# A change to a kernel

A Trainium2 kernel in Tile. Each change is traced through the code before it is run; then its result is given, and at the end why.

## The inputs

From the reference program:

~~~python
D_MODEL = 1024
BATCH = 1
SEQ = 512
DEPTH = 1
MLA_HEADS = 8
MLA_Q_LORA = 256
MLA_KV_LORA = 128
MLA_NOPE = 64
MLA_ROPE = 32
MLA_V = 64
MLA_QK = MLA_NOPE + MLA_ROPE
MLA_WIDTH = MLA_HEADS * MLA_V
ROPE_THETA = 10000.0
FOX_HEADS = 8
FOX_HEAD_DIM = 64
FOX_WIDTH = FOX_HEADS * FOX_HEAD_DIM
Q_BLOCK = 128
IN_SPLIT_SIZES = (MLA_Q_LORA, MLA_KV_LORA, MLA_ROPE, FOX_WIDTH, FOX_WIDTH, FOX_WIDTH, FOX_HEADS, D_MODEL, D_MODEL)
IN_COLS = MLA_Q_LORA + MLA_KV_LORA + MLA_ROPE + 3 * FOX_WIDTH + FOX_HEADS + 2 * D_MODEL
N_EXPERTS = 64
N_GROUPS = 8
TOPK_GROUPS = 4
TOP_K = 6
D_EXPERT = 256
D_SHARED = 256
ROUTED_SCALE = 2.5
EXPERT_BLOCK = 128
N_MOD = 6
NORM_EPS = 1e-6
NEG_INF = -1e30
HEAD_DIM = 64
H_NSA = 4
H_DIL = 6
H_SB = 6
DIL_PAIRS = ((128, 1), (512, 4), (2048, 16))
N_DIL_GROUPS = len(DIL_PAIRS)
H_PER_DIL = H_DIL // N_DIL_GROUPS
CMP_LEN = 32
CMP_STRIDE = 16
CMP_HIDDEN = 128
SEL_BLOCK = 64
SEL_TOPK = 16
WIN_NSA = 512
D_FF = 4 * D_MODEL
RMS_EPS = 1e-6
def setup_inputs(seed=0):
    out = dict(first_inputs(seed))
    for name, value in second_inputs(seed + 1).items():
        if name != "x":
            out[name + "_2"] = value
    return out
def setup_inputs(seed=0):
    import zlib
    import numpy as np
    out = dict(_drawn_inputs(seed))
    spreads = {}
    factors = {'g_mix_norm': 3.141,
     'g_q_lat': 8.0,
     'g_kv_lat': 6.682,
     'norm_mix_2': 4.624,
     'norm_mlp_2': 3.387,
     'qk_gain_nsa_2': 8.0,
     'qk_gain_dil_2': 8.0,
     'cmp_pe_2': 2.871}
    for name, (base, spread) in spreads.items():
        noise = np.random.default_rng([zlib.crc32(name.encode()), seed]).standard_normal(out[name].shape)
        drawn = base * np.exp(spread * noise) if base else spread * noise
        out[name] = jnp.asarray(drawn.astype(out[name].dtype))
    for name, factor in factors.items():
        out[name] = (out[name] * factor).astype(out[name].dtype)
    return out
~~~

## The kernel

This version passes the check below. Parts that the changes do not touch are left out, as marked.

~~~python
import math
from contextlib import ExitStack
import numpy as np
import concourse.bass as bass
import concourse.tile as tile
from concourse import mybir
from concourse.bass import ds
from concourse._compat import with_exitstack
F32 = mybir.dt.float32
F32R = mybir.dt.float32r
BF = mybir.dt.bfloat16
I32 = mybir.dt.int32
U32 = mybir.dt.uint32
AF = mybir.ActivationFunctionType
OP = mybir.AluOpType
AX = mybir.AxisListType
T, D, NCH = 512, 1024, 4
KC = D // 128
NEG = -1e30
EPS = 1e-6
def const_table():
    p = np.arange(128)
# ... lines 23 to 44 left out
    def __init__(self, hi, lo):
        self.hi, self.lo = hi, lo
class Kern:
    def __init__(self, ctx, tc, I, out):
        self.ctx, self.tc, self.nc, self.I, self.out = ctx, tc, tc.nc, I, out
        self.keep = ctx.enter_context(tc.tile_pool(name="keep", bufs=1))
        self.wp = ctx.enter_context(tc.tile_pool(name="wp", bufs=1))
        self.ps = ctx.enter_context(tc.tile_pool(name="ps", bufs=1, space=bass.MemoryType.PSUM))
    RAW, HALF = 2048, 1024
    NHI, NLO = 3, 3
    def raw(self, n):
        return self.rp.tile([128, self.RAW], F32, name="raw", bufs=self.nraw)[:, :n]
    def hilo(self, n):
        hi = self.wp.tile([128, self.HALF], F32R, name="whi", bufs=self.NHI)[:, :n]
        lo = self.wp.tile([128, self.HALF], F32R, name="wlo", bufs=self.NLO)[:, :n]
        return hi, lo
    def acc(self, name="acc"):
        return self.ps.tile([128, 512], F32, name=name, tag="acc", bufs=4)
    def sps(self, name="s"):
        return self.ps.tile([128, 512], F32, name=name, tag="s", bufs=2)
    def tps(self, name="t"):
        return self.ps.tile([128, 512], F32, name=name, tag="t", bufs=2)
    def split(self, src, hi, lo):
        self.nc.scalar.activation(hi, src, AF.Copy)
        self.nc.vector.tensor_tensor(lo, src, hi.bitcast(F32), op=OP.subtract)
    def order(self, a, b):
        self.tc.add_manual_dep(b.ins, a.ins.name, mybir.DependencyInfo(
            mybir.DependencyClass.NoSync, mybir.DependencyReason.DATA), reason="order")
    def load_w(self, w, c0, n, k0=0, nk=KC):
        r = self.raw(nk * n).rearrange("p (k n) -> p k n", n=n)
        self.nc.sync.dma_start(r, w.rearrange("(k p) n -> p k n", p=128)[:, k0:k0 + nk, c0:c0 + n])
        return r
    def split_w(self, r):
        _, nk, n = r.shape
        hi, lo = self.hilo(nk * n)
        hi = hi.rearrange("p (k n) -> p k n", n=n)
        lo = lo.rearrange("p (k n) -> p k n", n=n)
        self.split(r, hi, lo)
        return Split(hi, lo)
    def mm3(self, out, lh, ll, rh, rl, start, stop):
        mm = self.nc.tensor.matmul
        mm(out, lh, rh, start=start, stop=False)
        mm(out, lh, rl, start=False, stop=False)
        mm(out, ll, rh, start=False, stop=stop)
    def stream(self, w, c0, n, nk=KC, k0=0):
        r = self.load_w(w, c0, n, k0, nk)
        h = min(nk, self.HALF // n)
        parts = [self.split_w(r[:, j:j + h]) for j in range(0, nk, h)]
        class B:
            def hi(_, k, s):
                return parts[k // h].hi[:, k % h, s]
            def lo(_, k, s):
                return parts[k // h].lo[:, k % h, s]
        return B()
    def proj(self, out, wb, s, act, nk=KC, k0=0, nk_total=None):
        tot = nk_total or nk
        for k in range(nk):
            self.mm3(out, wb.hi(k, s), wb.lo(k, s), act.hi[:, k0 + k, :], act.lo[:, k0 + k, :],
                     start=(k0 + k == 0), stop=(k0 + k == tot - 1))
    def rowcast(self, dst, src_row):
        self.nc.sync.dma_start(dst, src_row.to_broadcast(dst.shape))
    def consts(self):
        nc, keep, I = self.nc, self.keep, self.I
        self.cst = keep.tile([128, 8], F32, name="cst")
        nc.sync.dma_start(self.cst, I["cst"][:, :8])
        with self.tc.tile_pool(name="cs", bufs=1) as tp:
            jp = tp.tile([128, 128], I32, name="jp")
            nc.gpsimd.iota(jp, pattern=[[1, 128]], base=0, channel_multiplier=-1)
            self.ident = keep.tile([128, 128], F32, name="ident")
            nc.vector.tensor_scalar(self.ident, jp[:, :128], 0.0, None, op0=OP.is_equal)
            self.identb = keep.tile([128, 128], BF, name="identb")
            nc.vector.tensor_copy(self.identb, self.ident)
            self.cmask = keep.tile([128, 128], BF, name="cmask")
            nc.vector.tensor_scalar(self.cmask, jp[:, :128], 0.0, NEG, op0=OP.is_gt, op1=OP.mult)
            self.before = keep.tile([128, 128], BF, name="before")
            nc.vector.tensor_scalar(self.before, jp[:, :128], 0.0, None, op0=OP.is_gt)
            self.onesb = keep.tile([128, 128], BF, name="onesb")
            nc.vector.memset(self.onesb, 1.0)
            self.ones = keep.tile([128, 128], F32, name="ones")
            nc.vector.memset(self.ones, 1.0)
        self.eps = keep.tile([128, 1], F32, name="eps")
        nc.vector.memset(self.eps, EPS)
        rows = self.keep.tile([96, 128], F32, name="rows")
        nc.vector.memset(rows, 0.0)
        self.col0 = {}
        at = 0
# ... lines 131 to 137 left out
        self.cols = keep.tile([128, 96], F32, name="cols")
        nc.vector.tensor_copy(self.cols, pc[:, :96])
        self.cond = keep.tile([128, 8], F32, name="cond")
        self.act_last = nc.scalar.activation(self.cond, self.cols[:, :8], AF.Silu)
    def col(self, name, j):
        return self.cols[:, self.col0[name] + j:self.col0[name] + j + 1]
    def mod_first(self, pool, between):
        nc, I = self.nc, self.I
        condb = pool.tile([128, KC, 32], F32, name="condb", tag="w2k", bufs=4)
        nc.vector.tensor_copy(condb, self.cond[:, :, None].to_broadcast([128, KC, 32]))
        row = pool.tile([1, 2048], F32, name="brow", tag="o3")
# ... lines 149 to 160 left out
        sm = pool.tile([128, 512], F32, name="msm", tag="w2k", bufs=4)
# ... lines 162 to 165 left out
        mc = pool.tile([128, 4, 4], F32, name="mc")
# ... lines 167 to 169 left out
        nc, I = self.nc, self.I
# ... lines 171 to 188 left out
    def rsqrt(self, y, ms, t):
        v = self.nc.vector
        v.tensor_scalar(y.bitcast(I32), ms.bitcast(I32), -0.5, 1597463007.0, op0=OP.mult, op1=OP.add)
        v.tensor_scalar(ms, ms, -0.5, None, op0=OP.mult)
        for _ in range(3):
            v.tensor_tensor(t, y, y, op=OP.mult)
            v.tensor_tensor(t, t, ms, op=OP.mult)
            v.scalar_tensor_tensor(y, t, 1.5, y, op0=OP.add, op1=OP.mult)
    def rstd(self, srcs, st, scr, width=D, after=None):
        nc, n = self.nc, len(srcs)
        for j, src in enumerate(srcs):
            d = nc.scalar.activation(scr(j), src, AF.Square, accum_out=st[:, j:j + 1])
            if after is not None:
                self.order(after, d)
        ms = st[:, 0:n]
        nc.vector.tensor_scalar(ms, ms, 1.0 / width, EPS, op0=OP.mult, op1=OP.add)
        self.rsqrt(st[:, 2 * n:3 * n], ms, st[:, n:2 * n])
        return [st[:, 2 * n + j:2 * n + j + 1] for j in range(n)]
    def softmax_p(self, wk, s_ps, n):
        nc = self.nc
        st = wk.tile([128, 4], F32, name="st", tag="st", bufs=12)
        nc.vector.tensor_reduce(st[:, 1:2], s_ps[:, :n], axis=AX.X, op=OP.max, negate=True)
        P = wk.tile([128, 512], F32, name="P", tag="P", bufs=4)
        nc.scalar.activation(P[:, :n], s_ps[:, :n], AF.Exp, bias=st[:, 1:2], accum_out=st[:, 2:3])
        nc.vector.reciprocal(st[:, 3:4], st[:, 2:3])
        return P, st
    def to_pt(self, P, PT, i):
        nc = self.nc
        t = self.tps()
        for kb in range(i + 1):
            nc.tensor.transpose(t[:, kb * 128:(kb + 1) * 128], P[:, kb * 128:(kb + 1) * 128], self.ident)
        dst = PT[:, :i + 1, i * 128:(i + 1) * 128]
        src = t[:, :(i + 1) * 128].rearrange("p (k q) -> p k q", q=128)
        nc.scalar.activation(dst, src, AF.Copy)
    def causal_pair(self, wk, qs, ks, vs, o):
        nc = self.nc
        PTs = []
        for hs in range(2):
            PT = wk.tile([128, 4, 512], F32, name="PT", tag="PT", bufs=2)
# ... lines 228 to 242 left out
    def rope_pos(self, pool):
        self.pos = pool.tile([128, 512], I32, name="ri", tag="w2k", bufs=4)
        self.rowcast(self.pos, self.I["positions"])
    def rope_tables(self, pool):
        nc, pi = self.nc, self.pos
        tab = pool.tile([128, 4, 512], F32, name="rope", tag="o2")
# ... lines 249 to 257 left out
        for name, off in (("cos", 0.25), ("sin", 0.0)):
            kk = pool.tile([128, 512], F32, name="kk", tag="w2k", bufs=4)
# ... lines 260 to 274 left out
    def phase_a(self):
        nc, tc, I = self.nc, self.tc, self.I
        self.modd = tc.dram_tile([4, D], F32, name="modd")
        right = ExitStack()
        self.rp, self.nraw = right.enter_context(tc.tile_pool(name="ar", bufs=1, side="right")), 3
        hp = right.enter_context(tc.tile_pool(name="ah", bufs=1, side="right"))
        hT = Split(hp.tile([128, KC, T], F32R, name="hh", tag="hh"), hp.tile([128, KC, T], F32R, name="hl", tag="hl"))
        att = ExitStack()
        ap = att.enter_context(tc.tile_pool(name="aa", bufs=1, side="right"))
        def unit(name, dt=F32):
            return ap.tile([128, 2, 512], dt, name=name, tag="u4", bufs=12)
        def w2k(name):
            return ap.tile([128, 512], F32, name=name, tag="w2k", bufs=4)
# ... lines 288 to 296 left out
        NL = 424
        wr = w.rearrange("(k p) n -> p k n", p=128)
        lraw, lws = [], {}
        def lat_load(h):
            r = ap.tile([128, 4, NL], F32, name="lraw", tag="PT", bufs=2)
            nc.sync.dma_start(r[:, :, 0:416], wr[:, 4 * h:4 * h + 4, 0:416])
            nc.sync.dma_start(r[:, :, 416:424], wr[:, 4 * h:4 * h + 4, 1952:1960])
            lraw.append(r)
        def lat_w(j):
            if j not in lws:
                lws[j] = self.split_w(lraw[j // 2][:, 2 * (j % 2):2 * (j % 2) + 2])
            return lws[j]
        mc = self.mod_first(ap, lambda: (lat_load(0), lat_w(0), lat_w(1)))
        lat_load(1)
        st = ap.tile([128, 12], F32, name="xst")
# ... lines 312 to 316 left out
        scc = ap.tile([128, KC], F32, name="scc")
        nc.vector.scalar_tensor_tensor(scc, mc[:, 8:16], 1.0, self.cols[:, g0:g0 + KC], op0=OP.add, op1=OP.mult)
        for k in range(KC):
            t = (self.tps, self.sps)[k % 2]()
            for i in range(NCH):
                d = nc.tensor.transpose(t[:, i * 128:(i + 1) * 128], xs[i][:, k * 128:(k + 1) * 128], self.ident)
                self.order(self.mod_last, d)
            f = w2k("hf")
            if k % 2:
                nc.scalar.activation(f, t, AF.Identity, scale=scc[:, k:k + 1], bias=mc[:, k:k + 1])
            else:
                nc.vector.tensor_scalar(f, t, scc[:, k:k + 1], mc[:, k:k + 1], op0=OP.mult, op1=OP.add)
            self.split(f, hT.hi[:, k, :], hT.lo[:, k, :])
        ql = ap.tile([128, 4, T], F32R, name="ql", tag="o0")
        kl = ap.tile([128, 4, T], F32R, name="kl", tag="o1")
# ... lines 332 to 342 left out
            def __getitem__(_, i):
                return lts[i[1] // 2][i[0], i[1] % 2, i[2]]
        lat = Lat()
        ls = ap.tile([128, 24], F32, name="ls")
# ... lines 347 to 352 left out
        bf = ap.tile([128, 8], F32, name="bf")
        self.rowcast(bf, I["b_forget"])
        lf = ap.tile([128, 4, 8], F32, name="lf")
        for c in range(NCH):
            nc.vector.tensor_scalar(lat[:, c, 0:256], ps[c][:, 0:256], ls[:, 16 + c:17 + c], None, op0=OP.mult)
            nc.scalar.activation(lat[:, c, 256:384], ps[c][:, 256:384], AF.Copy, scale=ls[:, 20 + c:21 + c])
            nc.scalar.activation(lat[:, c, 384:416], ps[c][:, 384:416], AF.Copy)
            nc.vector.tensor_tensor(lf[:, c, :], ps[c][:, 416:424], bf, op=OP.add)
        for j, (o, jo, gn, gj) in enumerate(((qlat, 0, "g_q_lat", 0), (qlat, 1, "g_q_lat", 1), (kvlat, 0, "g_kv_lat", 0))):
# ... lines 362 to 364 left out
            f = ap.tile([128, 512], F32, name="lf_", tag="w2k", bufs=4)
# ... lines 366 to 370 left out
        t12 = ap.tile([64, 512], F32, name="t12", tag="w2k", bufs=4)
        nc.vector.tensor_tensor(t12[0:32], t[:32], cos[0:32], op=OP.mult)
        nc.vector.tensor_tensor(t12[32:64], t[:32], sin[0:32], op=OP.mult)
        sel = ap.tile([64, 96], F32, name="sel")
# ... lines 375 to 380 left out
        fb = ap.tile([128, 4, 512], F32, name="fb", tag="o3")
# ... lines 382 to 386 left out
        def forget():
            z = ap.tile([128, 4, 8], F32, name="z")
            e = ap.tile([128, 4, 8], F32, name="ze")
            nc.scalar.activation(e, lf, AF.Abs)
            nc.scalar.activation(e, e, AF.Exp, scale=-1.0)
            nc.scalar.activation(e, e, AF.Ln, bias=1.0)
            nc.vector.scalar_tensor_tensor(z, lf, 0.0, e, op0=OP.min, op1=OP.subtract)
            pF = self.tps()
# ... lines 395 to 398 left out
            nc.scalar.activation(Fp, pF[:8], AF.Copy)
            nc.scalar.activation(Fn, pF[:8], AF.Copy, scale=-1.0)
            return Fp, Fn
        jp = ap.tile([128, 512], I32, name="jp", tag="w2k", bufs=4)
        nc.gpsimd.iota(jp, pattern=[[1, 512]], base=0, channel_multiplier=-1)
        ucat = w2k("ucat")
        nc.vector.tensor_scalar(ucat, jp, 0.0, None, op0=OP.is_ge)
        Fp, Fn = forget()
        fqt, fkt, fvt = [], [], []
        def fox_qk(g, parts=(0, 1)):
            for tl, base, F, row in [((fqt, 416, Fp, 64), (fkt, 928, Fn, 65))[j] for j in parts]:
                wb = self.stream(w, base + g * 256, 256)
                for j in range(2):
# ... lines 412 to 418 left out
                    sc = 0.125 if tl is fqt else 1.0
                    nc.scalar.activation(t[0:64, 0, :], p[0:64], AF.Copy, scale=sc)
                    nc.scalar.activation(t[0:64, 1, :], p[64:128], AF.Copy, scale=sc)
        fox_qk(0, (0,))
        wq = self.load_w(I["w_q_up"][0], 0, 768, 0, 2)
# ... lines 424 to 443 left out
        for pr in range(4):
# ... lines 445 to 453 left out
            for u in range(2):
# ... lines 455 to 457 left out
                for k in range(2):
                    s = slice(h * 96, (h + 1) * 96)
                    self.mm3(p[:96], wqs[k].hi[:, s], wqs[k].lo[:, s], qlat.hi[:, k, :], qlat.lo[:, k, :],
                             k == 0, k == 1)
                nc.scalar.activation(qt[0:64, u, :], p[0:64], AF.Copy, scale=msc)
                t2 = ap.tile([96, 512], F32, name="t2", tag="w2k", bufs=4)
                nc.vector.tensor_tensor(t2[64:96], px[j * 32:(j + 1) * 32], sin[j * 32:(j + 1) * 32], op=OP.mult)
# ... lines 465 to 484 left out
        om = Split(ap.tile([128, 4, T], F32R, name="omh", tag="o0"), ap.tile([128, 4, T], F32R, name="oml", tag="o1"))
        of = Split(ap.tile([128, 4, T], F32R, name="ofh", tag="o2"), ap.tile([128, 4, T], F32R, name="ofl", tag="o3"))
        def heads_of(qt, kt, vt, pr, n, o):
            self.causal_pair(ap, [qt[pr][:n, u, :] for u in range(2)], [kt[pr][:n, u, :] for u in range(2)],
                             [lambda kb, j=pr % 2 * 2 + u: vt[pr // 2][:, kb, j * 64:(j + 1) * 64] for u in range(2)],
                             Split(o.hi[:, pr, :], o.lo[:, pr, :]))
        def mla_pair(pr):
            heads_of(q_t, k_t, v_t, pr, 96, om)
        def fox_v(g):
            wb = self.stream(w, 1440 + g * 256, 256)
            fv = unit("fv").rearrange("p a (b n) -> p (a b) n", n=256)
            fvt.append(fv)
            for c in range(NCH):
                p = self.acc()
                cc = slice(c * 128, (c + 1) * 128)
                for k in range(KC):
                    self.mm3(p[:, :256], hT.hi[:, k, cc], hT.lo[:, k, cc], wb.hi(k, ar), wb.lo(k, ar),
                             k == 0, k == KC - 1)
                nc.scalar.activation(fv[:, c, :], p[:, :256], AF.Copy)
        def fox_pair(pr):
            heads_of(fqt, fkt, fvt, pr, 66, of)
        gt = []
        def gates(b):
            t = unit("gt")
            gt.append(t)
            wb = self.stream(w, 1960 + b * 256, 256)
            for j in range(2):
                p = self.acc()
                self.proj(p, wb, slice(j * 128, (j + 1) * 128), hT)
                nc.scalar.activation(t[:, j, :], p, AF.Tanh, scale=0.5)
        mods = []
        for j in range(2, 6):
            acc = []
            def first(q, j=j, acc=acc):
                if not acc:
                    acc.extend(self.mod_steps(j, ap.tile([128, D], F32, name="macc")))
                acc[q]()
            mods += [lambda q=q, f=first: f(q) for q in range(4)]
        def mod_some(n):
            for _ in range(n):
                mods.pop(0)()
# ... lines 526 to 555 left out
        mg = Split(hp.tile([128, KC, T], F32R, name="mgh", tag="hh"), hp.tile([128, KC, T], F32R, name="mgl", tag="hl"))
        for b in range(4):
            wa = self.stream(I["w_o_mla"][0], b * 256, 256, nk=4)
            wf = self.stream(I["w_o_fox"][0], b * 256, 256, nk=4)
            for j in range(2):
# ... lines 561 to 565 left out
                f = ap.tile([128, 512], F32, name="mf", tag="w2k", bufs=4)
                f2 = ap.tile([128, 512], F32, name="mf2", tag="w2k", bufs=4)
                nc.vector.scalar_tensor_tensor(f, gt[m // 2][:, m % 2, :], 1.0, pa, op0=OP.add, op1=OP.mult)
                nc.vector.scalar_tensor_tensor(f2, gt[4 + m // 2][:, m % 2, :], 1.0, pf, op0=OP.add, op1=OP.mult)
                nc.vector.tensor_tensor(f, f, f2, op=OP.add)
                nc.scalar.activation(mg.hi[:, m, :], f, AF.Copy, scale=0.5)
                nc.vector.scalar_tensor_tensor(mg.lo[:, m, :], f, 0.5, mg.hi[:, m, :].bitcast(F32),
                                               op0=OP.mult, op1=OP.subtract)
# ... lines 574 to 576 left out
        with tc.tile_pool(name="wo", bufs=1, side="right") as wo:
            mgate = wo.tile([128, D], F32, name="mgate")
            for half in range(2):
# ... lines 580 to 595 left out
                for c in range(2):
                    for n in range(2):
                        s = slice(n * 512, (n + 1) * 512)
                        f = wo.tile([128, 512], F32, name="of", bufs=2)
# ... lines 600 to 603 left out
    def open_mid(self):
        self.mid = self.ctx.enter_context(self.tc.tile_pool(name="mid", bufs=1))
        self.xres = self.mid.tile([128, NCH, D], F32, name="xres")
        self.mods = ExitStack()
        mp = self.mods.enter_context(self.tc.tile_pool(name="mods", bufs=1))
        self.gff = mp.tile([128, D], F32, name="gff")
        self.shf = mp.tile([128, D], F32, name="shf")
        self.af = mp.tile([128, D], F32, name="af")
    def ffn_mod(self, pool):
        g = pool.tile([128, D], F32, name="gfn")
        self.rowcast(g, self.I["g_ffn_norm"])
        self.rowcast(self.af, self.modd[2:3, :])
        self.rowcast(self.shf, self.modd[1:2, :])
        self.rowcast(self.gff, self.modd[3:4, :])
        self.nc.vector.scalar_tensor_tensor(self.af, self.af, 1.0, g, op0=OP.add, op1=OP.mult)
    NBR = 9
    AHEAD = 2
    def expert_loads(self, e, dyn=False):
        nc, I = self.nc, self.I
# ... lines 623 to 628 left out
        tiles = []
# ... lines 630 to 639 left out
    def slot_info(self, cols, ne, base, pay, out):
        nc, ep = self.nc, self.ep
        pi = self.sps("pi")
        for j in range(ne):
            oh = ep.tile([128, NCH, 128], BF, name="oh", bufs=2)
# ... lines 645 to 650 left out
        t = ep.tile([128, 8, 8], F32, name="sli", bufs=2)
        nc.vector.tensor_copy(t[:, :ne, 0:7], v)
        t = t[:, :ne]
        a = ep.tile([128, 8, 3], F32, name="slj", bufs=2)[:, :ne]
# ... lines 655 to 661 left out
    def gather(self, xg, tok):
        return self.nc.gpsimd.indirect_dma_start(
            out=xg, out_offset=None, in_=self.h2d, in_offset=bass.IndirectOffsetOnAxis(ap=tok, axis=0),
            bounds_check=T - 1, oob_is_err=False)
    def expert_in(self, ws, xg):
        nc, ep = self.nc, self.ep
        xT = Split(ep.tile([128, KC, 128], F32R, name="xth", bufs=2), ep.tile([128, KC, 128], F32R, name="xtl", bufs=2))
# ... lines 669 to 681 left out
        hs = ep.tile([128, 256], F32, name="hs", bufs=2)
# ... lines 683 to 685 left out
    def expert_out(self, hs, ws, row, gate):
# ... lines 687 to 690 left out
        hT = ep.tile([128, 2, 128], F32, name="hT", bufs=2)
        nc.vector.tensor_copy(hT, t[:, :256].rearrange("p (j n) -> p j n", j=2))
        y = ep.tile([128, D], F32, name="y", bufs=2)
        for n in range(2):
# ... lines 695 to 699 left out
            else:
                nc.scalar.activation(y[:, :512], p, AF.Copy, scale=gate)
        return nc.gpsimd.indirect_dma_start(
            out=self.yd, out_offset=bass.IndirectOffsetOnAxis(ap=row, axis=0), in_=y, in_offset=None,
            bounds_check=T * 6 - 1, oob_is_err=False)
    def phase_b(self):
        nc, tc, I = self.nc, self.tc, self.I
        xr = self.xres
        E = 64
        bwx = ExitStack()
        self.rp, self.nraw = bwx.enter_context(tc.tile_pool(name="bw", bufs=1)), self.NBR
        loads = {e: self.expert_loads(e) for e in range(self.AHEAD)}
        rt = bwx.enter_context(tc.tile_pool(name="rt", bufs=1))
# ... lines 713 to 715 left out
        hp = hd.enter_context(tc.tile_pool(name="bh", bufs=1, side="right"))
        hT = Split(hp.tile([128, KC, T], F32R, name="h2h"), hp.tile([128, KC, T], F32R, name="h2l"))
        for i in range(NCH):
            st = hp.tile([128, 3], F32, name="st2", bufs=2)
            h2 = hp.tile([128, D], F32, name="h2", tag="h2", bufs=2)
            scr = hp.tile([128, D], F32, name="scr2", tag="scr", bufs=1)
# ... lines 722 to 735 left out
        lg = hp.tile([64, 512], F32, name="lg")
# ... lines 737 to 740 left out
        sco = hp.tile([128, NCH, E], F32, name="sco")
        nc.scalar.activation(sco, pt[:, :256].rearrange("p (c e) -> p c e", c=NCH), AF.Sigmoid)
        br = hp.tile([128, E], F32, name="br")
        self.rowcast(br, I["b_router"])
        cho = hp.tile([128, NCH, E], F32, name="cho")
        nc.vector.tensor_tensor(cho, sco, br[:, None, :].to_broadcast([128, NCH, E]), op=OP.add)
        it = hp.tile([128, 64], I32, name="it")
        nc.gpsimd.iota(it, pattern=[[1, 64]], base=0, channel_multiplier=0)
        i64 = hp.tile([128, 64], F32, name="i64")
        nc.vector.tensor_copy(i64, it)
        g8 = hp.tile([128, NCH, 8, 8], F32, name="g8")
# ... lines 752 to 754 left out
        gs = hp.tile([128, NCH, 8], F32, name="gs")
        nc.vector.tensor_tensor(gs, g8[:, :, :, 0], g8[:, :, :, 1], op=OP.add)
        gm = hp.tile([128, NCH, 8], F32, name="gm")
        gi = hp.tile([128, NCH, 8], U32, name="gi")
        gif = hp.tile([128, NCH, 8], F32, name="gif")
# ... lines 760 to 763 left out
        gk = hp.tile([128, NCH, 8], F32, name="gk")
        g1 = hp.tile([128, NCH, 8], F32, name="g1")
# ... lines 766 to 776 left out
        em = hp.tile([128, NCH, 8], F32, name="em")
        ei = hp.tile([128, NCH, 8], U32, name="ei")
        eif = hp.tile([128, NCH, 8], F32, name="eif")
# ... lines 780 to 783 left out
        M = hp.tile([128, NCH, E], F32, name="M")
        kx = hp.tile([128, NCH, E], F32, name="kx")
        o = hp.tile([128, NCH, E], F32, name="o1", bufs=2)
# ... lines 787 to 789 left out
        for j in range(1, 6):
            o = hp.tile([128, NCH, E], F32, name="o1", bufs=2)
# ... lines 792 to 795 left out
        sm = hp.tile([128, NCH, 2], F32, name="sm")
# ... lines 797 to 800 left out
        Mb = hp.tile([128, NCH, E], BF, name="Mb")
# ... lines 802 to 808 left out
        posm = rt.tile([128, NCH, E], F32, name="posm")
# ... lines 810 to 815 left out
        cnt = rt.tile([1, E + 1], I32, name="cnt")
        nc.vector.tensor_copy(cnt[:, :E], pc[0:1, :E])
        nc.vector.tensor_reduce(cnt[:, E:E + 1], pc[0:1, :E], axis=AX.X, op=OP.max)
        pay = rt.tile([128, NCH, E, 7], BF, name="pay")
        ip = hp.tile([128, 1], I32, name="ip")
        nc.gpsimd.iota(ip, pattern=[[0, 1]], base=0, channel_multiplier=1)
        ipf = hp.tile([128, 1], F32, name="ipf")
# ... lines 823 to 833 left out
        for b in range(4):
            ib_ = hp.tile([128, 128], I32, name="iob", bufs=2)
            nc.gpsimd.iota(ib_, pattern=[[1, 128]], base=128 * b, channel_multiplier=0)
            t = rt.tile([128, 128], BF if b == 0 else F32, name=f"iota{b}")
# ... lines 838 to 840 left out
        hs = Split(hp.tile([128, 2, T], F32R, name="shh"), hp.tile([128, 2, T], F32R, name="shl"))
        sgs = []
        for j in range(2):
            p = self.acc()
            self.proj(p, wg, slice(j * 128, (j + 1) * 128), hT)
            sg = hp.tile([128, 512], F32, name="sg", tag="h2", bufs=2)
# ... lines 847 to 855 left out
        for n in range(2):
            wd = self.stream(I["w_sh_down"][0], n * 512, 512, nk=2)
            s = slice(n * 512, (n + 1) * 512)
            for c in range(NCH):
# ... lines 860 to 863 left out
                f = hp.tile([128, 512], F32, name="shf", tag="scr", bufs=1)
# ... lines 865 to 868 left out
        self.ep = ep = ex.enter_context(tc.tile_pool(name="be", bufs=1, side="right"))
        xgs = []
        for j in range(3):
            t = ep.tile([128, D], F32, name=f"xg{j}")
            nc.vector.memset(t, 0.0)
            xgs.append(t)
        tok = ep.tile([128, E], I32, name="tok")
        row = ep.tile([128, E], I32, name="row")
        gate = ep.tile([128, E], F32, name="gate")
        scat = []
        def info(b):
            s = slice(b * 8, (b + 1) * 8)
            self.slot_info(lambda j: posm[:, :, b * 8 + j], 8, 0, lambda j, c: pay[:, c, b * 8 + j, :],
                           (tok[:, s], row[:, s], gate[:, s]))
        def out(e, hs):
            d = self.expert_out(hs, loads.pop(e), row[:, e:e + 1], gate[:, e:e + 1])
            for o in scat:
                tc.declare_no_dep(d.ins, o.ins, reason="rows of the buffer are unique")
            scat.append(d)
# ... lines 888 to 903 left out
        with tc.If(mx > 128):
            with tc.For_i(0, E) as e:
                c4 = ep.tile([128, NCH], F32, name="c4")
                nc.vector.tensor_copy(c4, posm[:, :, ds(e, 1)].rearrange("p c o -> p (c o)"))
                p4 = ep.tile([128, NCH, 7], BF, name="p4")
                nc.vector.tensor_copy(p4, pay[:, :, ds(e, 1), :].rearrange("p c o f -> p (c o) f"))
                ne = nc.values_load(cnt[0:1, ds(e, 1)], min_val=0, max_val=T)
                for b in range(1, NCH):
                    with tc.If(ne > 128 * b):
                        ws = self.expert_loads(e, dyn=True)
                        o1 = ep.tile([128, 1], I32, name="o_tok")
                        o2 = ep.tile([128, 1], I32, name="o_row")
                        o3 = ep.tile([128, 1], F32, name="o_gate")
# ... lines 917 to 921 left out
        with tc.tile_pool(name="cb", bufs=1) as cp:
            gfin = cp.tile([128, D], F32, name="gfin")
            self.rowcast(gfin, I["g_final"].rearrange("(o d) -> o d", o=1))
            yv = self.yd.rearrange("(t k) d -> t k d", k=6)
            for i in range(NCH):
                yt = cp.tile([128, 6, D], F32, name="yt", bufs=2)
# ... lines 928 to 934 left out
                st = cp.tile([128, 3], F32, name="st3", bufs=2)
# ... lines 936 to 938 left out
    def norm_chunk(self, pool, i, gname, hT, after=None):
# ... lines 940 to 942 left out
        xn = pool.tile([128, D], F32, name="xn", tag="xn", bufs=2)
        st = pool.tile([128, 3], F32, name="nst", bufs=2)
        rs = self.rstd([x], st, lambda j: xn, after=after)[0]
        nc.vector.tensor_scalar(xn, x, rs, None, op0=OP.mult)
        for h in range(2):
# ... lines 948 to 951 left out
            f = pool.tile([128, 4, 128], F32, name="nf", tag="nf", bufs=2)
            nc.vector.tensor_tensor(f, t.rearrange("p (k n) -> p k n", k=4),
                                    self.cols[:, g0 + 4 * h:g0 + 4 * h + 4, None].to_broadcast([128, 4, 128]),
                                    op=OP.mult)
            sl = (slice(None), slice(4 * h, 4 * h + 4), slice(i * 128, (i + 1) * 128))
            self.split(f, hT.hi[sl], hT.lo[sl])
    def qk_norm(self, pool, p, gcol, dst):
        nc = self.nc
        n = p.shape[-1]
        sq = pool.tile([128, 512], F32, name="qsq", tag="w2k", bufs=3)[:, :n]
        nc.scalar.activation(sq, p, AF.Square)
        tot = self.tps()
        nc.tensor.matmul(tot[:, :n], self.bd, sq, start=True, stop=True)
        r = pool.tile([128, 512], F32, name="qr", tag="w2k", bufs=3)[:, :n]
        nc.scalar.activation(r, tot[:, :n], AF.Ln, bias=self.eps, scale=1.0 / 64)
        nc.scalar.activation(r, r, AF.Exp, scale=-0.5)
        t = pool.tile([128, 512], F32, name="qt", tag="w2k", bufs=3)[:, :n]
        nc.vector.tensor_tensor(t, r, r, op=OP.mult)
        nc.vector.scalar_tensor_tensor(t, tot[:, :n], -0.5 / 64, t, op0=OP.mult, op1=OP.mult)
        nc.vector.scalar_tensor_tensor(r, t, 1.5, r, op0=OP.add, op1=OP.mult)
        for u in range(2):
            if dst[u] is None:
                continue
            s = slice(u * 64, (u + 1) * 64)
            nc.vector.scalar_tensor_tensor(dst[u], p[s], gcol[u][s], r[s], op0=OP.mult, op1=OP.mult)
    def phase_c(self):
        nc, tc, I = self.nc, self.tc, self.I
        ar = slice(0, None)
        xr = self.xres
        rx = ExitStack()
        self.rp, self.nraw = rx.enter_context(tc.tile_pool(name="cr", bufs=1)), 3
        right = ExitStack()
        hp = right.enter_context(tc.tile_pool(name="chp", bufs=1, side="right"))
        hT = Split(hp.tile([128, KC, T], F32R, name="c_hh", tag="hh"), hp.tile([128, KC, T], F32R, name="c_hl", tag="hl"))
        cat = hp.tile([128, 6, T], F32, name="cat")
# ... lines 987 to 989 left out
        with tc.tile_pool(name="cn", bufs=1, side="right") as np_:
# ... lines 991 to 993 left out
        ap = att.enter_context(tc.tile_pool(name="ca", bufs=1, side="right"))
        cst = I["cst"][:, 8:8 + 22 * 512].rearrange("p (a n) -> p a n", a=22)
        def w2k(name, dt=F32):
            return ap.tile([128, 512], dt, name=name, tag="w2k", bufs=3)
        def unit(name):
            return ap.tile([128, 2, 512], F32, name=name, tag="u4", bufs=6)
        bd = self.bd = ap.tile([128, 128], F32, name="bd")
# ... lines 1001 to 1003 left out
        g = ap.tile([128, 6], F32, name="gains")
# ... lines 1005 to 1007 left out
        gq = ap.tile([128, 2], F32, name="gq")
        nc.vector.tensor_scalar(gq[:, 0:1], g[:, 0:1], 0.125, None, op0=OP.mult)
        nc.vector.tensor_scalar(gq[:, 1:2], g[:, 4:5], 0.125, None, op0=OP.mult)
        gk = ap.tile([128, 1], F32, name="gk")
# ... lines 1012 to 1014 left out
        for j in range(3):
            f = w2k("mkf")
            nc.sync.dma_start(f, cst[:, 13 + j, :])
            m = ap.tile([128, 512], BF, name=f"mk{j}")
            nc.vector.tensor_copy(m, f)
            mk.append(m)
        cm = ap.tile([128, 4, 31], F32, name="cm")
        nc.sync.dma_start(cm, I["cst"][:, 8 + 22 * 512:].rearrange("p (c n) -> p c n", c=4))
        cmb = ap.tile([128, 124], BF, name="cmb")
        nc.vector.tensor_scalar(cmb, cm.rearrange("p c n -> p (c n)"), -1.0, -NEG, op0=OP.add, op1=OP.mult)
        smask = ap.tile([128, 128], BF, name="smask")
        nc.vector.tensor_scalar(smask, self.before, -1.0, -NEG, op0=OP.add, op1=OP.mult)
        ntri = ap.tile([128, 128], F32R, name="ntri")
        nc.vector.tensor_scalar(ntri, self.before, -1.0, None, op0=OP.add)
        nones = ap.tile([128, 128], F32R, name="nones")
        nc.vector.tensor_scalar(nones, self.ones, -1.0, None, op0=OP.mult)
        def aug(t, rows):
            nc.sync.dma_start(t[64:66], rows)
        def nsa_q():
            qa = []
            wb = self.stream(w, 0, 256)
            for j in range(2):
                t = unit("qa")
                aug(t, cst[0:2, 6 + 2 * j:8 + 2 * j, :])
                p = self.acc()
                self.proj(p, wb, slice(j * 128, (j + 1) * 128), hT)
                self.qk_norm(ap, p, [gq[:, 0:1]] * 2, [t[0:64, u, :] for u in range(2)])
                qa.append(t)
            return qa
        def nsa_kv():
            N = 396
            kvt = ap.tile([128, 4, 128], F32, name="kvt")
            kvc = w2k("kvc").rearrange("p (c n) -> p c n", c=4)
            ksw = w2k("ksw").rearrange("p (c n) -> p c n", c=4)
            gt = ap.tile([128, 4, 12], F32, name="gt")
            raws = [self.load_w(w, 256, N, 4 * h, 4) for h in range(2)]
            ps = [self.acc() for _ in range(NCH)]
            for q in range(4):
                wb = self.split_w(raws[q // 2][:, 2 * (q % 2):2 * (q % 2) + 2])
                for k in range(2):
                    kk = 2 * q + k
                    for c in range(NCH):
                        cc = slice(c * 128, (c + 1) * 128)
                        self.mm3(ps[c][:, :N], hT.hi[:, kk, cc], hT.lo[:, kk, cc], wb.hi[:, k], wb.lo[:, k],
                                 kk == 0, kk == KC - 1)
            for c in range(NCH):
                nc.scalar.activation(kvc[:, c], ps[c][:, 0:128], AF.Copy)
                p4 = ps[c][:, 128:384].rearrange("p (s v d) -> p v s d", s=2, v=2)
                nc.vector.tensor_copy(ksw[:, c].rearrange("p (s d) -> p s d", s=2), p4[:, 0])
                nc.scalar.activation(kvt[:, c, 0:128].rearrange("p (s d) -> p s d", s=2), p4[:, 1], AF.Copy)
                nc.vector.tensor_scalar(gt[:, c, :], ps[c][:, 384:396], -80.0, None, op0=OP.max)
            nc.scalar.activation(gt, gt, AF.Exp, scale=-1.0)
            nc.vector.tensor_scalar(gt, gt, 1.0, None, op0=OP.add)
            nc.vector.reciprocal(gt, gt)
            ks = unit("ks")
            for j in range(2):
                nc.sync.dma_start(ks[64:66, j, :], cst[0:2, 10, :])
            t = self.tps()
            for c in range(NCH):
                nc.tensor.transpose(t[:, c * 128:(c + 1) * 128], ksw[:, c], self.ident)
            self.qk_norm(ap, t, [gk, gk], [ks[0:64, u, :] for u in range(2)])
            return kvc, kvt, gt, ks
        def nsa_cmp(kvc):
            w1 = []
            for c in range(2):
                t = ap.tile([128, 16, 128], F32, name="w1", tag="PT", bufs=2)
                nc.sync.dma_start(t, I["cmp_w1_2"][0, c].rearrange("(a p) h -> p a h", p=128))
                w1.append(t)
            misc = ap.tile([128, 512], F32, name="misc", tag="w2k", bufs=3)
            w2 = misc[:, 0:128].rearrange("p (c d) -> p c d", c=2)
            nc.sync.dma_start(w2, I["cmp_w2_2"][0].rearrange("c h d -> h c d"))
            per = misc[0:32, 128:256]
            nc.sync.dma_start(per, I["cmp_pe_2"][0].rearrange("c (a l) d -> (c a) (l d)", l=2))
            t = self.tps()
            nc.tensor.transpose(t[:, :32], per, self.ident[:32, :32])
            pe = misc[:, 256:288].rearrange("p (c a) -> p c a", c=2)
            nc.vector.tensor_copy(pe, t[:, :32].rearrange("p (c a) -> p c a", c=2))
            t = self.tps()
            for c in range(NCH):
                nc.tensor.transpose(t[:, c * 128:(c + 1) * 128], kvc[:, c], self.ident)
            raws = [ap.tile([128, 512], F32, name="craw", tag="P", bufs=4)[:, :496].rearrange("p (a n) -> p a n", a=16)
                    for _ in range(2)]
            for c in range(2):
                raw = raws[c]
# ... lines 1099 to 1106 left out
            for c in range(2):
                for a in range(16):
                    nc.tensor.matmul(ph[:, c * 31:(c + 1) * 31], w1[c][:, a, :], raws[c][:, a, :],
                                     start=(a == 0 and c == 0), stop=(a == 15), skip_group_check=True)
            hid, tg = misc[:, 288:350], misc[:, 352:414]
            nc.vector.tensor_copy(hid, ph[:, :62])
            nc.scalar.activation(tg, ph[:, :62], AF.Square)
            nc.vector.tensor_scalar(tg, tg, 0.044715, 1.0, op0=OP.mult, op1=OP.add)
            nc.vector.tensor_tensor(tg, tg, hid, op=OP.mult)
            nc.vector.tensor_scalar(tg, tg, -50.0, None, op0=OP.max)
            nc.scalar.activation(tg, tg, AF.Exp, scale=-2.0 * math.sqrt(2.0 / math.pi))
            nc.vector.tensor_scalar(tg, tg, 1.0, None, op0=OP.add)
            nc.vector.reciprocal(tg, tg)
            nc.vector.tensor_tensor(hid, hid, tg, op=OP.mult)
            kc = ap.tile([128, 32], F32, name="kc")
            vc = ap.tile([31, 64], F32, name="vc")
            p = self.acc()
            nc.tensor.matmul(p[:64, :31], w2[:, 0, :], hid[:, 0:31], start=True, stop=True)
            kf = misc[:, 416:447]
            nc.vector.memset(kf, 0.0)
            nc.vector.tensor_copy(kf[0:64], p[:64, :31])
# ... lines 1128 to 1133 left out
        def block_proj(c0, b, fin):
            wb = self.stream(w, c0 + 256 * b, 256)
            for j in range(2):
                p = self.acc()
                self.proj(p, wb, slice(j * 128, (j + 1) * 128), hT)
                fin(2 * b + j, p)
        dl = [None] * 6
        def dil_fin(j, p):
            t = dl[j] = unit("dqk")
            if j < 3:
                aug(t, cst[0:2, 2 * j:2 * j + 2, :])
            else:
                for u in range(2):
                    nc.sync.dma_start(t[64:66, u, :], cst[0:2, 10, :])
            gc = gq[:, 1:2] if j < 3 else g[:, 5:6]
            self.qk_norm(ap, p, [gc, gc], [t[0:64, u, :] for u in range(2)])
        sb = [None] * 6
        def sb_fin(j, p):
            t = sb[j] = ap.tile([128, 512], F32, name=f"sqk{j}")
            nc.scalar.activation(t, p, AF.Copy, scale=0.125 if j < 3 else 1.0)
        def v_proj(c0, name):
            vt = ap.tile([128, 4, 384], F32, name=name)
# ... lines 1156 to 1167 left out
        def nsa_pair(pr, qt, ks, kvt, gt, kc, vc):
# ... lines 1169 to 1179 left out
            P = ap.tile([128, 512], F32, name="Pc", tag="P", bufs=4)
            P3 = P[:, :248].rearrange("p (a n) -> p a n", n=31)
            st = ap.tile([128, 3, 8], F32, name="cst", bufs=2)
# ... lines 1183 to 1194 left out
            for u in range(2):
# ... lines 1196 to 1199 left out
                pc = ap.tile([31, 512], F32, name="PTc", tag="PTd", bufs=3)
                nc.vector.tensor_copy(pc, t[:31])
                nc.tensor.matmul(po[u * 64:(u + 1) * 64], vc, pc, start=True, stop=False)
            for src in range(2):
                PTs = []
                for u in range(2):
                    PT = ap.tile([128, 4, 512], F32, name="PT", tag="PT", bufs=2)
# ... lines 1207 to 1221 left out
        def dil_all(vt):
            po = self.acc("po")
            for u in range(2):
                rows = slice(u * 64, (u + 1) * 64)
                for i in range(NCH):
                    n = (i + 1) * 128
                    st = ap.tile([128, 16], F32, name="dst", bufs=2)
                    Ps = []
                    for gr in range(3):
# ... lines 1231 to 1237 left out
                        P = ap.tile([128, 512], F32, name="P", tag="P", bufs=4)
                        nc.scalar.activation(P[:, :m], s[:, :m], AF.Exp, bias=st[:, gr:gr + 1],
                                             accum_out=st[:, 3 + gr:4 + gr])
                        Ps.append((P, k0, m))
                    nc.vector.tensor_reduce(st[:, 6:7], st[:, 0:3], axis=AX.X, op=OP.min)
                    nc.scalar.activation(st[:, 7:10], st[:, 0:3], AF.Exp, scale=-1.0, bias=st[:, 6:7])
                    nc.vector.tensor_tensor(st[:, 10:13], st[:, 7:10], st[:, 3:6], op=OP.mult)
                    nc.vector.tensor_reduce(st[:, 13:14], st[:, 10:13], axis=AX.X, op=OP.add)
                    nc.vector.reciprocal(st[:, 14:15], st[:, 13:14])
                    first = True
                    for gr in range(3):
# ... lines 1249 to 1254 left out
                        PT = ap.tile([128, 4, 128], F32, name="PTd", tag="PTd", bufs=3)
# ... lines 1256 to 1263 left out
        def sb_pair(pr, vt):
# ... lines 1265 to 1267 left out
            A = [self.sps("sbA") for _ in range(2)]
            B = [self.tps("sbB") for _ in range(2)]
            C = [self.acc("sbC") for _ in range(2)]
            def at(u, kb):
                return ((A[u], 0), (B[u], 0), (C[u], 0), (B[u], 384))[kb]
            def score(u, kb, start):
                t, c0 = at(u, kb)
                n = 512 - kb * 128
                rows = slice(u * 64, (u + 1) * 64)
                mm(t[:, c0:c0 + n], tk[rows, kb * 128:(kb + 1) * 128], tq[rows, kb * 128:], start=start, stop=False,
                   skip_group_check=True)
                mm(t[:, c0:c0 + 128], self.identb, smask, start=False, stop=True, skip_group_check=True)
# ... lines 1280 to 1285 left out
            pt = [ap.tile([128, 4, 512], F32R, name="sp", tag="PT", bufs=2) for _ in range(2)]
            pc = ap.tile([128, 2, 512], F32R, name="spc")
            for u in range(2):
                for kb, t, n in ((1, B[u], 512), (2, C[u], 256), (0, A[u], 512)):
                    t = t[:, :n]
                    e = ap.tile([128, 512], F32, name="sbe", tag="P", bufs=4)[:, :n]
                    nc.scalar.activation(e, t, AF.Abs)
                    nc.scalar.activation(e, e, AF.Exp, scale=-1.0)
                    nc.scalar.activation(e, e, AF.Ln, bias=1.0)
                    nc.vector.scalar_tensor_tensor(e, t, 0.0, e, op0=OP.max, op1=OP.add)
                    c2 = slice(256 * u, 256 * u + 256)
# ... lines 1297 to 1299 left out
            def part(u, kb, j):
                h = sp[u, 1 if kb == 3 else kb]
                c0 = at(u, kb)[1]
                return (h.hi, h.lo)[j][:, c0:c0 + 512 - kb * 128]
            def after(u, kb):
                t, c0 = at(u, kb)
                for k2 in range(kb + 1, NCH):
                    o = c0 + (k2 - kb) * 128
                    for j in range(2):
                        mm(t[:, o:o + 512 - k2 * 128], nones, part(u, k2, j), start=False, stop=False,
                           skip_group_check=True)
            def tri(t, h):
                for j, x in enumerate((h.hi, h.lo)):
                    mm(t, ntri, x, start=False, stop=(j == 1), skip_group_check=True)
            def weights(t):
                n = t.shape[-1]
                a = ap.tile([128, 512], F32, name="sba", tag="PTd", bufs=3)[:, :n]
                nc.scalar.activation(a, t, AF.Exp)
                return a
            def out(a, u, kb, start, stop):
                c0 = at(u, kb)[1]
                mm(po[u * 64:(u + 1) * 64, kb * 128:], vt[:, kb, (2 * pr + u) * 64:(2 * pr + u + 1) * 64],
                   a[:, c0:c0 + 512 - kb * 128], start=start, stop=stop, skip_group_check=True)
# ... lines 1323 to 1336 left out
            nc.scalar.activation(cat[:, 3 + pr, :], po, AF.Copy)
        kvc, kvt, gt, ks = nsa_kv()
        qa = nsa_q()
        kc, vc = nsa_cmp(kvc)
        block_proj(1804, 0, sb_fin)
        block_proj(1804, 1, sb_fin)
# ... lines 1343 to 1373 left out
        mT = Split(hp.tile([128, KC, T], F32R, name="m_hh", tag="hh"), hp.tile([128, KC, T], F32R, name="m_hl", tag="hl"))
        nr = ExitStack()
        np_ = nr.enter_context(tc.tile_pool(name="mn", bufs=1, side="right"))
        co = Split(np_.tile([128, 6, T], F32R, name="cath"), np_.tile([128, 6, T], F32R, name="catl"))
# ... lines 1378 to 1383 left out
        up = uh.enter_context(tc.tile_pool(name="mu", bufs=1, side="right"))
        for half in range(2):
            u = Split(up.tile([128, 16, T], F32R, name="uh", bufs=1), up.tile([128, 16, T], F32R, name="ul", bufs=1))
            for b in range(8):
                wb = self.stream(I["w_up_2"][0], half * 2048 + b * 256, 256)
                for j in range(2):
                    p = self.acc()
                    self.proj(p, wb, slice(j * 128, (j + 1) * 128), mT)
                    f = up.tile([128, 512], F32, name="mr", bufs=2)
# ... lines 1393 to 1413 left out
    def store_x(self):
        for i in range(NCH):
            self.nc.sync.dma_start(self.out[0, i * 128:(i + 1) * 128, :], self.xres[:, i, :])
@with_exitstack
def block_kernel(ctx, tc, I, out, phases="A"):
    K = Kern(ctx, tc, I, out)
# ... lines 1420 to 1422 left out
    else:
# ... lines 1424 to 1428 left out
        if "B" in phases:
            with tc.tile_pool(name="xx", bufs=1) as xp:
                K.rp, K.nraw = xp, 2
                K.modd = tc.dram_tile([4, D], F32, name="modd")
                for j in range(2, 6):
                    for f in K.mod_steps(j, xp.tile([128, D], F32, name="macc")):
# ... lines 1435 to 1444 left out
_INS = ['x', 'c', 'positions', 'w_mod', 'b_mod', 'g_mix_norm', 'w_in', 'b_forget', 'g_q_lat', 'w_q_up', 'g_kv_lat',
# ... lines 1446 to 1448 left out
def kernel(**inputs):
# ... lines 1450 to 1453 left out
    arrays, I = {}, {}
    for name in _INS + ['cst']:
        a = _np.ascontiguousarray(inputs[name]) if name != 'cst' else const_table()
        arrays[f"in_{name}_dram"] = a
        I[name] = nc.dram_tensor(f"in_{name}_dram", a.shape, mybir.dt.from_np(a.dtype), kind="ExternalInput").ap()
    out = nc.dram_tensor("out_0_dram", (1, T, D), F32, kind="ExternalOutput").ap()
# ... lines 1460 to 1464 left out
~~~

## The check

Each version is built for the chip and then run in the instruction-level simulator with its race detector on. The run must end, and the outputs must be finite and agree with the reference within bounds. A version can fail by a data race, a semaphore race, a deadlock, NaN or inf, wrong values, a read of memory that it has not written, or a refusal by the build. The simulator fills memory that was never written with NaN and refuses most reads of bytes that still belong to an earlier tile. Tile gives a tile its slot at its first write; tiles of one tag take their slots in the order in which the code first writes them, while other ready work may be reordered; a deadlock over slots is found when the kernel is built.

## Change 1, to the kernel above

~~~diff
--- before.py
+++ after.py
@@ -967,7 +967,8 @@
         nc.scalar.activation(r, r, AF.Exp, scale=-0.5)
         t = pool.tile([128, 512], F32, name="qt", tag="w2k", bufs=3)[:, :n]
         nc.vector.tensor_tensor(t, r, r, op=OP.mult)
-        nc.vector.scalar_tensor_tensor(t, tot[:, :n], -0.5 / 64, t, op0=OP.mult, op1=OP.mult)
+        nc.scalar.activation(sq, tot[:, :n], AF.Identity, bias=self.eps, scale=1.0 / 64)
+        nc.vector.scalar_tensor_tensor(t, sq, -0.5, t, op0=OP.mult, op1=OP.mult)
         nc.vector.scalar_tensor_tensor(r, t, 1.5, r, op0=OP.add, op1=OP.mult)
         for u in range(2):
             if dst[u] is None:
@@ -1044,8 +1045,8 @@
         def nsa_kv():
             N = 396
             kvt = ap.tile([128, 4, 128], F32, name="kvt")
-            kvc = w2k("kvc").rearrange("p (c n) -> p c n", c=4)
-            ksw = w2k("ksw").rearrange("p (c n) -> p c n", c=4)
+            kvc, ksw = [ap.tile([128, 512], F32, name=n, tag="PTd", bufs=3).rearrange("p (c n) -> p c n", c=4)
+                        for n in ("kvc", "ksw")]
             gt = ap.tile([128, 4, 12], F32, name="gt")
             raws = [self.load_w(w, 256, N, 4 * h, 4) for h in range(2)]
             ps = [self.acc() for _ in range(NCH)]
@@ -1080,7 +1081,7 @@
                 t = ap.tile([128, 16, 128], F32, name="w1", tag="PT", bufs=2)
                 nc.sync.dma_start(t, I["cmp_w1_2"][0, c].rearrange("(a p) h -> p a h", p=128))
                 w1.append(t)
-            misc = ap.tile([128, 512], F32, name="misc", tag="w2k", bufs=3)
+            misc = ap.tile([128, 512], F32, name="misc", tag="P", bufs=4)
             w2 = misc[:, 0:128].rearrange("p (c d) -> p c d", c=2)
             nc.sync.dma_start(w2, I["cmp_w2_2"][0].rearrange("c h d -> h c d"))
             per = misc[0:32, 128:256]
~~~

### Trace

1. The diff, hunk by hunk.
- Hunk 1, `qk_norm`: adds a ScalarE `Identity` that reads PSUM `tot[:, :n]` (tag `t`) and rewrites `sq` (tag `w2k`, bufs 3) with bias `self.eps` and scale 1/64. The next VectorE op reads `sq` with -0.5 in place of `tot` with -0.5/64.
- Hunk 2, `nsa_kv`: `kvc` and `ksw`, [128,512] F32, move from tag `w2k` (3) to tag `PTd` (3).
- Hunk 3, `nsa_cmp`: `misc`, [128,512] F32, moves from tag `w2k` (3) to tag `P` (4).

2. Hunk 1, values. The new `sq` is tot/64 + eps, and `t` becomes -0.5·(tot/64+eps)·r². `r` came from `Ln` with `bias=self.eps, scale=1.0 / 64`, so the Newton step now uses the same argument as the estimate. Against the old form only 1e-6 is added, which moves the step toward the reference formula.

3. Hunk 1, legality. ScalarE reads PSUM and writes fp32 to SBUF. `self.eps` is [128,1], written by `nc.vector.memset(self.eps, EPS)` in `consts`; `sq` and `tot[:, :n]` span 128 partitions. The Trainium skill, "ScalarE: Activation LUTs", lists identity in every table set, so no extra set is needed. The VectorE op now has two SBUF inputs, `sq` and `t`, both starting at partition 0, so they share a quadrant.

4. Hunk 1, hazards. Does the rewrite of `sq` overtake `nc.tensor.matmul(tot[:, :n], self.bd, sq, ...)`? The `Identity` reads `tot`, which that matmul writes, so it waits for its completion. ScalarE neighbours: `Exp` on `r` before, another tile. VectorE no longer touches the bank of `tot`; both readers are on ScalarE.

5. Hunk 1, slots. Previously `sq` was released after the matmul. Now it lives until the VectorE op that needs `t`. First writes go `sq`, `r`, `t`, and all three are live together: three slots out of 3. Any other live `w2k` tile whose release depends on this call would deadlock. Trips in `nsa_q`: j=0 takes all three slots; j=1 takes the slot of `sq` after the -0.5 op, the slot of `t` after the 1.5 op, and the slot of `r` after the two `dst` writes. None of those releases needs call j=1. The `dst` tiles, tag `u4`, are first written by the DMA into their rows 64:66; `ks` plus two `qa` make 3 of 6.

6. Other `w2k` holders in phase C. `mkf` is released after its copy into `mk{j}`. `kvc` lived across the calls in `nsa_kv` and `nsa_q` until `nsa_cmp`; it moves away. `ksw` and `misc` also move away. `misc` holds `kf`, which may meet a `qk_norm` call in lines 1128 to 1133; it no longer occupies `w2k`. No printed line leaves another long-lived `w2k` tile. Lines 1099 to 1106, 1128 to 1133, 1156 to 1167 and 1343 to 1373 are left out.

7. Hunk 2, tag `PTd`. The reading order is `nsa_kv()`, `nsa_q()`, `nsa_cmp(kvc)`, then `block_proj(1804, ...)`. `kvc` is first written by `nc.scalar.activation(kvc[:, c], ...)`, `ksw` by `tensor_copy(ksw[:, c]...)`: slots 1 and 2 of 3. `ksw` is released after four transposes in `nsa_kv`; `kvc` after four transposes in `nsa_cmp`. The other users, `PTc`, `PTd` and `sba`, belong to `nsa_pair`, `dil_all` and `sb_pair`, not called in the printed lines before `nsa_cmp` ends. All declare `bufs=3`, and each is 2048 bytes per partition, as are the new tiles. The space is unchanged. All 4×128 columns are written for c=0..3 before the transposes read them.

8. Hunk 3, tag `P`, bufs 4. In `nsa_cmp` the first writes are `misc` (DMA into `w2`), then two `craw` tiles: 3 of 4 live. `craw` is read by the 32 matmuls into `ph`; `misc` lives to `tensor_copy(kf[0:64], ...)` and the lines that follow. `kc` and `vc`, the returned tiles, are separate allocations, so `misc` can be released when the function ends. Could a later user need four `P` slots while `misc` is live? `dil_all` holds three `P` tiles at once and `sb_pair` writes `sbe`, but the release of `misc` depends on `nsa_cmp` work, which needs `w2k`, `acc`, `t` and `PT` slots and its own two `craw` tiles, not later `P` tiles. Every `P` tile is 2048 bytes with `bufs=4`, so no growth. The regions of `misc` (0:128, 128:256 on 32 partitions, 256:288, 288:350, 352:414, 416:447) are each written before their read; `kf` gets its `memset`.

9. Weighing. The riskiest new access is the longer life of `sq`, which fills all three `w2k` slots in every `qk_norm` call. It is closed by the moves of `kvc`, `ksw` to `tag="PTd"` and `misc` to `tag="P"`, which leave the tag free in the printed code. Values stay within rounding. The version should pass.

Verdict before the run: it passes the check (chance of passing: 85 in 100).

### Result

The version passed the check.

## Why change 1 passed

A near version deadlocked:

~~~text
DeadlockException: Deadlock detected!
Tile qt_11203 (needed by I-11204, InstTensorTensor from kernel.py::969) is waiting for a slot of tag 'w2k' of pool 'ca' (bufs=3); all of that tag's slots are held by kvc_11046, qr_11200, qsq_11196.
Tile whi_11462 (needed by I-11464, InstActivation from kernel.py::68) is waiting for a slot of tag 'whi' (without tag= or offset=, a tile's tag is its name) of pool 'wp' (bufs=3); all of that tag's slots are held by whi_11394, whi_11398, whi_11458.
[cut]
~~~

From that version to this one:

~~~diff
--- before.py
+++ after.py
@@ -1046,6 +1046,6 @@
             N = 396
             kvt = ap.tile([128, 4, 128], F32, name="kvt")
-            kvc = w2k("kvc").rearrange("p (c n) -> p c n", c=4)
-            ksw = w2k("ksw").rearrange("p (c n) -> p c n", c=4)
+            kvc, ksw = [ap.tile([128, 512], F32, name=n, tag="PTd", bufs=3).rearrange("p (c n) -> p c n", c=4)
+                        for n in ("kvc", "ksw")]
             gt = ap.tile([128, 4, 12], F32, name="gt")
             raws = [self.load_w(w, 256, N, 4 * h, 4) for h in range(2)]
@@ -1082,5 +1082,5 @@
                 nc.sync.dma_start(t, I["cmp_w1_2"][0, c].rearrange("(a p) h -> p a h", p=128))
                 w1.append(t)
-            misc = ap.tile([128, 512], F32, name="misc", tag="w2k", bufs=3)
+            misc = ap.tile([128, 512], F32, name="misc", tag="P", bufs=4)
             w2 = misc[:, 0:128].rearrange("p (c d) -> p c d", c=2)
             nc.sync.dma_start(w2, I["cmp_w2_2"][0].rearrange("c h d -> h c d"))
~~~

The weak place is slot pressure on tag `w2k` of pool `ca` (`bufs=3`). The new `Identity` rewrites `sq`, and `scalar_tensor_tensor(t, sq, -0.5, t, ...)` reads it, so `qsq`, `qr` and `qt` are live together: three of three slots. The deciding rule is the check's statement on Tile: a tile gets its slot at its first write, and a deadlock over slots is found at build.

The line that keeps it right moves `kvc` and `ksw` to `tag="PTd"`. The near version left `kvc` in `w2k`. Its message shows `qt_11203` waiting while `kvc_11046`, `qr_11200` and `qsq_11196` hold all slots. `qsq` and `qr` are freed only after ops that need `qt`. `kvc` is freed only by its transposes in `nsa_cmp`, and those write a tile of tag `t` whose first write comes, in code order, after the `tot` tiles of `nsa_q`, each of which needs a new `qsq` in the full tag `w2k`. The message is cut; the `whi` wait is likely a consequence. No program was built, so nothing reached a chip.

The original kernel also had `kvc` in `w2k`, but `sq` was released after the matmul into `tot`, so `kvc`, `qr` and `qt` fit in the three slots.

The move of `misc` to `tag="P"` likely guards the same case inside `nsa_cmp`; separately it is not run. The pass settles nothing about the chip.

The trace in hindsight. Steps 5 and 6 decided it: three live `w2k` tiles per `qk_norm` call, with `kvc` named as the long-lived holder that had to leave; the near version's message names that tile. 

Step 6 rested on left-out lines of `nsa_cmp` for whether `kf` meets a `qk_norm` call, and for other long-lived `w2k` tiles. Step 7 rested on the left-out call order of `nsa_pair`, `dil_all` and `sb_pair`; step 8 on `kc` and `vc` not needing `misc` afterwards. The pass settles that none of these deadlocks the build; whether the move of `misc` was needed stays not run.

To carry over. When a change adds a later read or rewrite of a tile from a shared tag, recount how many tiles of that tag are live at once against `bufs`, including long-lived tiles of the callers that span the call.
